# A change to a kernel

A Trainium2 kernel in Tile. Each change is traced through the code before it is run; then its result is given, and at the end why.

## The inputs

From the reference program:

~~~python
D_MODEL = 1024
BATCH = 1
SEQ = 1024
DEPTH = 1
D_RNN = 1024
N_LRU_BLOCKS = 16
LRU_BLOCK = D_RNN // N_LRU_BLOCKS
CONV_WIDTH = 4
LRU_C = 8.0
ATTN_GROUPS = ((128, 1), (512, 4), (2048, 16))
N_GROUPS = len(ATTN_GROUPS)
HEADS_PER_GROUP = 4
HEAD_DIM = 128
ATTN_WIDTH = N_GROUPS * HEADS_PER_GROUP * HEAD_DIM
ATTN_OUT_WIDTH = HEADS_PER_GROUP * HEAD_DIM
ROPE_DIM = HEAD_DIM // 4
ROPE_THETA = 500000.0
Q_BLOCK = 128
N_BRANCHES = 2
D_FF = ((8 * D_MODEL // 3 + 255) // 256) * 256
IN_WIDTH = 2 * D_RNN + 3 * ATTN_WIDTH + N_BRANCHES * D_MODEL
EPS = 1e-6
NEG = -1e30
kernel_name = "hawk_dilated_attn_hybrid_block"
_drawn_inputs = setup_inputs
def setup_inputs(seed: int = 0) -> dict:
    key = jax.random.key(seed)
    ks = jax.random.split(key, 24)
    f32 = jnp.float32
    def nrm(k, shape, fan_in):
        return jax.random.normal(k, shape, f32) * (fan_in ** -0.5)
    def gain(k):
        return 1.0 + 0.02 * jax.random.normal(k, (DEPTH, D_MODEL), f32)
    x = jax.random.normal(ks[0], (BATCH, SEQ, D_MODEL), f32)
    offset = jax.random.randint(ks[1], (BATCH, 1), 0, 4096, dtype=jnp.int32)
    positions = offset + jnp.arange(SEQ, dtype=jnp.int32)[None, :]
    u = jax.random.uniform(ks[2], (DEPTH, D_RNN), f32, 0.9, 0.999)
    a_base = u ** (1.0 / LRU_C)
    lru_lambda = jnp.log(a_base) - jnp.log1p(-a_base)
    return {
        "x": x,
        "positions": positions,
        "pre_mix_norm": gain(ks[3]),
        "w_in": nrm(ks[4], (DEPTH, D_MODEL, IN_WIDTH), D_MODEL),
        "conv_w": nrm(ks[5], (DEPTH, CONV_WIDTH, D_RNN), CONV_WIDTH),
        "conv_b": 0.01 * jax.random.normal(ks[6], (DEPTH, D_RNN), f32),
        "w_rg": nrm(ks[7], (DEPTH, N_LRU_BLOCKS, LRU_BLOCK, LRU_BLOCK), LRU_BLOCK),
        "b_rg": 0.01 * jax.random.normal(ks[8], (DEPTH, D_RNN), f32),
        "w_ig": nrm(ks[9], (DEPTH, N_LRU_BLOCKS, LRU_BLOCK, LRU_BLOCK), LRU_BLOCK),
        "b_ig": 0.01 * jax.random.normal(ks[10], (DEPTH, D_RNN), f32),
        "lru_lambda": lru_lambda,
        "w_lru_proj": nrm(ks[11], (DEPTH, D_RNN, D_MODEL), D_RNN),
        "w_attn_proj": nrm(ks[12], (DEPTH, ATTN_OUT_WIDTH, D_MODEL), ATTN_OUT_WIDTH),
        "w_out": nrm(ks[13], (DEPTH, D_MODEL, D_MODEL), D_MODEL),
        "post_mix_norm": gain(ks[14]),
        "pre_ffn_norm": gain(ks[15]),
        "w_ffn_gate": nrm(ks[16], (DEPTH, D_MODEL, D_FF), D_MODEL),
        "w_ffn_up": nrm(ks[17], (DEPTH, D_MODEL, D_FF), D_MODEL),
        "w_ffn_down": nrm(ks[18], (DEPTH, D_FF, D_MODEL), D_FF),
        "post_ffn_norm": gain(ks[19]),
    }
def setup_inputs(seed=0):
    import zlib
    import numpy as np
    out = dict(_drawn_inputs(seed))
    spreads = {}
    factors = {'b_rg': 8.0,
     'b_ig': 8.0,
     'post_mix_norm': 3.489,
     'pre_ffn_norm': 3.426,
     'post_ffn_norm': 4.918}
    for name, (base, spread) in spreads.items():
        noise = np.random.default_rng([zlib.crc32(name.encode()), seed]).standard_normal(out[name].shape)
        drawn = base * np.exp(spread * noise) if base else spread * noise
        out[name] = __import__('jax').numpy.asarray(drawn.astype(out[name].dtype))
    for name, factor in factors.items():
        out[name] = (out[name] * factor).astype(out[name].dtype)
    return out
~~~

## The kernel

This version passes the check below. Parts that the changes do not touch are left out, as marked.

~~~python
import math
from contextlib import ExitStack, contextmanager
import concourse.bass as bass
import concourse.tile as tile
from concourse import mybir
from concourse._compat import with_exitstack
F32 = mybir.dt.float32
F32R = mybir.dt.float32r
I32 = mybir.dt.int32
AF = mybir.ActivationFunctionType
OP = mybir.AluOpType
PSUM = bass.MemoryType.PSUM
DRAM = bass.MemoryType.DRAM
S = 1024
D = 1024
KT = D // 128
NT = S // 128
NH = 4
NG = 3
DFF = 2816
NF = DFF // 128
EPS = 1e-6
NEG = -1e30
LRU_C = 8.0
QSCALE = 128 ** -0.5
WARM = 16
PRE = 4
PRE1 = 2
W4 = 2
P1B = 2
HB = (0, 1, 10, 19)
STEPS = tuple((s.split()[0], int(s.split()[1])) for s in "s0 0,e0 2,s1 2,e1 3,st 3,s2 3,e2 5,w2 6,mg 5,w1 6,v0 7,m0 8,a0 8,a1 8,w0 10,a2 11,a3 12,a4 14,a5 14".split(","))
STEPS0 = tuple((s.split()[0], int(s.split()[1])) for s in "s0 -3,e0 -3,s1 -2,e1 -2,st 0,s2 -1,e2 -1,mg 1,w2 1,w1 1,m0 4,w0 5,v0 -1,a0 4,a1 4,a2 5,a3 8,a4 8,a5 8".split(","))
EP0 = 178
EARLYA = ((188, (-3,)),)
EARLYW = ((185, 0), (189, 1))
UT = 2
EARLYP = {6: (0,), 7: (1,)}
ORDER = [(s[0], int(s[1])) for s in "t6 h1 p2 p3 x5 h0 t7 x6 x4 h2 x7 h3".split()]
# ... lines 40 to 43 left out
V_CB, V_BR, V_BI, V_LAM, V_CW, V_GP, V_END = 0, 8, 16, 24, 32, 64, 72
C_ID, C_M, C_M2, C_INV, C_SGN, C_END = 0, 128, 384, 512, 513, 514
def two_pi_parts():
    import numpy as np
    c1 = np.floor(2 * np.pi * 2 ** 9) / 2 ** 9
    c2 = np.floor((2 * np.pi - c1) * 2 ** 22) / 2 ** 22
    c3 = 2 * np.pi - c1 - c2
    return float(c1), float(c2), float(c3)
@with_exitstack
def block(ctx, tc, a, out):
    nc = tc.nc
    V, A, G, T = nc.vector, nc.scalar, nc.gpsimd, nc.tensor
    const = ctx.enter_context(tc.tile_pool(name="const", bufs=1))
    sm = ctx.enter_context(tc.tile_pool(name="sm", bufs=2))
    wctx = ExitStack()
    wp = wctx.enter_context(tc.tile_pool(name="wp", bufs=3, reuse_waits="tile"))
    vctx = ExitStack()
    vp = vctx.enter_context(tc.tile_pool(name="vp", bufs=2, reuse_waits="tile"))
    xctx = ExitStack()
    xf = xctx.enter_context(tc.tile_pool(name="xf", bufs=1, reuse_waits="tile"))
    rctx = ExitStack()
    w0p = rctx.enter_context(tc.tile_pool(name="w0p", bufs=2, reuse_waits="tile"))
    sctx = ExitStack()
    sp = sctx.enter_context(tc.tile_pool(name="sp", bufs=1, reuse_waits="tile"))
    bp = None
    hctx = ExitStack()
    hp = hctx.enter_context(tc.tile_pool(name="hp", bufs=4, side="right", reuse_waits="tile"))
    pp = ctx.enter_context(tc.tile_pool(name="pp", bufs=8, space=PSUM))
    dp = ctx.enter_context(tc.tile_pool(name="dp", bufs=1, space=DRAM))
    def b4(name, dt=F32, shape=(128, 1024)):
        return bp.tile(list(shape), dt, name=name, tag="b4")
    def ps(name="ps"):
        return pp.tile([128, 512], F32, name=name, tag="ps")
    def f(t):
        return t.bitcast(F32)
    def split(src, hi, lo, he=None, le=None):
        if he is G:
            G.tensor_scalar(hi, src, 1.0, 0.0, op0=OP.mult, op1=OP.add)
        else:
            A.activation(hi, src, AF.Copy)
        (le or V).tensor_sub(lo, src, f(hi))
    last_ld = [None]
    def load(dst, src):
        if last_ld[0] is None:
            last_ld[0] = nc.sync.dma_start(dst, src)
        else:
            with tc.issue_after(last_ld[0].ins):
                last_ld[0] = nc.sync.dma_start(dst, src)
    def wraw(name="wraw", shape=(128, 1024)):
        return wp.tile(list(shape), F32, name=name, tag="wraw", bufs=2)
    def load_split(src, hi, lo, he=None, le=None, raw=None):
        raw = raw or wraw()
        load(raw, src)
        split(raw, hi, lo, he, le)
    def wunit(src, n=1024, he=None, le=None, raw=None):
        hi = wp.tile([128, n], F32R, name="whi", tag="whi")
        lo = wp.tile([128, n], F32R, name="wlo", tag="wlo")
        load_split(src, hi, lo, he, le, raw and raw("wr"))
        return hi, lo
    def h_tiles(name):
        ts = [hp.tile([128, 4, 1024], F32R, name=f"{name}{u}", tag="h16") for u in range(2)]
        return ts, [ts[k // 4][:, k % 4, :] for k in range(KT)]
    def mm3(o, terms, first=True, last=True):
        n = len(terms)
        for i, (lh, ll, rh, rl) in enumerate(terms):
            T.matmul(o, lh, rh, start=(first and i == 0), stop=False)
            T.matmul(o, lh, rl, start=False, stop=False)
            T.matmul(o, ll, rh, start=False, stop=(last and i == n - 1))
    def gain_bc(ap, name, eng=None, mk=None):
        t = (mk or b4)(name)
        (eng.dma_start if eng else load)(t, bass.AP(tensor=ap.tensor, offset=ap.offset, ap=[[0, 128], [1, D]]))
        return t
    warm = sm.tile([128, 1], F32, name="warm", bufs=1)
    V.memset(warm, 1.0)
    A.activation(warm, warm, AF.Sqrt)
    epsc = sp.tile([128, 1], F32, name="epsc")
    V.memset(epsc, EPS)
    gneg, gpos = (sp.tile([128, 8], F32, name=n) for n in ("gneg", "gpos"))
    wz = sp.tile([128, 640], F32R, name="wz")
    V.memset(f(wz), 0.0)
    ones = sp.tile([128, 128], F32, name="ones")
    V.memset(ones, 1.0)
    pw = ps("pw")
    def keep_warm(n):
        for i in range(n):
            T.matmul(pw, wz[:, 0:128], wz[:, 128:640], start=True, stop=True)
    keep_warm(WARM)
    A.dma_start(gpos, a["vecs"][:, V_GP:V_END])
    cst = const.tile([128, C_END], F32, name="cst")
    A.dma_start(cst, a["consts"])
    vec = const.tile([128, V_GP], F32, name="vec")
# ... lines 135 to 138 left out
    def vcol(base, i):
        return vec[:, base + i:base + i + 1]
    last_act = [None]
    last_dve = [None]
    last_rb = [None]
    def rstd_of(ss):
        v = sm.tile([128, 1], F32, name="rv", bufs=4)
        V.tensor_scalar(v, ss, 1.0 / D, EPS, op0=OP.mult, op1=OP.add)
        s = sm.tile([128, 1], F32, name="rs", bufs=4)
        last_act[0] = A.activation(s, v, AF.Sqrt)
        r = sm.tile([128, 1], F32, name="rr", bufs=4)
        V.reciprocal(r, s)
        q = sm.tile([128, 1], F32, name="rq", bufs=4)
        V.scalar_tensor_tensor(q, r, v, r, op0=OP.mult, op1=OP.mult)
        V.tensor_scalar(q, q, -0.5, 1.5, op0=OP.mult, op1=OP.add)
        o = sm.tile([128, 1], F32, name="ro", bufs=4)
        last_dve[0] = V.tensor_mul(o, r, q)
        return o
    def norm_rows(src, gain, xn=None):
        if xn is None:
            xn = b4("xn")
        ss = sm.tile([128, 1], F32, name="ss", bufs=4)
        A.activation(xn, src, AF.Square, accum_out=ss)
        V.scalar_tensor_tensor(xn, src, rstd_of(ss), gain, op0=OP.mult, op1=OP.mult)
        return xn
    def nat(t, g):
        if g == 0:
            return t
        if g == 1:
            return t.rearrange("p (n i r) -> p n r i", n=2, r=4)
        return t.rearrange("p (m j) -> p j m", j=8)
    def srt(t, g):
        if g == 0:
            return t
        if g == 1:
            return t.rearrange("p (n r i) -> p n r i", n=2, r=4)
        return t.rearrange("p (j m) -> p j m", j=8)
    def half_in(p, g):
        if g == 0:
            return p
        if g == 1:
            return p.rearrange("p (i r) -> p r i", r=4)
        return p.rearrange("p (m j) -> p j m", j=8)
    def half_out(t, g, u):
        if g < 2:
            v = t[:, 512 * u:512 * u + 512]
            return v if g == 0 else v.rearrange("p (r i) -> p r i", r=4)
        return t.rearrange("p (j m) -> p j m", j=8)[:, :, 64 * u:64 * u + 64]
    def w_terms(w, k_, xh, xl, u, base=0):
        wh, wl = w
        c = slice(512 * u, 512 * u + 512)
        return [(wh[:, base + 128 * k:base + 128 * k + 128], wl[:, base + 128 * k:base + 128 * k + 128],
                 xh[k][:, c], xl[k][:, c]) for k in range(k_)]
    class Quad:
        pool = up = X = None
        P1B, W4 = 2, 1
        NAMES = dict(P1="b11", P2="b21", P6="t2", P7="t3", P5="t1", P3="b22", P4="t4")
        w = None
        def __init__(self, src, out, start=None, done=None):
            self.src, self.out, self.start, self.done = src, out, start, done
        def unit(self, src, names):
            hi = wp.tile([128, 1024], F32R, name="whi", tag="whi")
            lo = wp.tile([128, 1024], F32R, name="wlo", tag="wlo")
            split(src, hi, lo)
            for s, n in enumerate(names):
                c = slice(512 * s, 512 * s + 512)
                self.w[n] = hi[:, c], lo[:, c]
        def raw(self, s, name=None):
            if name:
                raw = Quad.pool.tile([128, 1024], F32, name=name)
            else:
                raw = wp.tile([128, 1024], F32, name="wraw", tag="wraw", bufs=2)
            load(raw, self.src[s])
            return raw
        def pre(self, name=None):
            self.w = {}
            self.unit(self.raw(0, name), ("P1", "P2"))
        def prep(self):
            r0, r1 = self.raw(0), self.raw(1)
            lo_, hi_ = slice(0, 512), slice(512, 1024)
            sa = Quad.pool.tile([128, 1024], F32, name="sa")
            sb = Quad.pool.tile([128, 1024], F32, name="sb")
            G.tensor_add(sb[:, lo_], r1[:, lo_], r1[:, hi_])
            G.tensor_sub(sa[:, lo_], sb[:, lo_], r0[:, lo_])
            G.tensor_sub(sa[:, hi_], r0[:, lo_], r1[:, lo_])
            G.tensor_sub(sb[:, hi_], r0[:, hi_], sa[:, lo_])
            if self.w is None:
                self.w = {}
                self.unit(r0, ("P1", "P2"))
            self.unit(sa, ("P6", "P7"))
            self.unit(sb, ("P5", "P3"))
            h4 = Quad.pool.tile([128, 512], F32R, name="w4h", bufs=Quad.W4)
            l4 = Quad.pool.tile([128, 512], F32R, name="w4l")
            split(r1[:, hi_], h4, l4)
            self.w["P4"] = h4, l4
        def mm(self, p):
            bank = ps("pq")
            wh, wl = self.w[p]
            xh, xl = Quad.X[self.NAMES[p]]
            mm3(bank, [(wh[:, 128 * k:128 * k + 128], wl[:, 128 * k:128 * k + 128],
                        xh[:, k, :], xl[:, k, :]) for k in range(4)])
            return bank
        def start_mm(self):
            self.b = self.mm("P1"), self.mm("P2")
        def keep(self):
            self.p1 = Quad.pool.tile([128, 512], F32, name="p1", bufs=Quad.P1B)
            A.activation(self.p1, self.b[0], AF.Copy)
        def head(self):
            self.start_mm()
            self.keep()
        def first(self):
            if self.start:
                self.start()
            self.out(0, 0, self.b[1], self.p1)
        def body(self):
            def plus(bank, x):
                y = Quad.up.tile([128, 512], F32, name="uw", bufs=3)
                V.tensor_add(y, bank, x)
                return y
            u2 = plus(self.mm("P6"), self.p1)
            yield
            w = plus(self.mm("P5"), u2)
            yield
            self.out(0, 1, self.mm("P3"), w)
            yield
            bank = self.mm("P7")
            self.out(1, 1, bank, w)
            v = plus(bank, u2)
            yield
            self.out(1, 0, self.mm("P4"), v)
# ... lines 269 to 271 left out
    def run_quads(quads, pre, tick=None):
        quads[0].prep()
        for j in range(pre):
            quads[j].first()
        for j, q in enumerate(quads):
            if j + 1 < len(quads):
                quads[j + 1].prep()
            for _ in q.body():
                if tick:
                    tick()
            if pre <= j + 1 < len(quads):
                quads[j + 1].head()
                if tick:
                    tick()
                quads[j + 1].first()
                if tick:
                    tick()
    rtd = dp.tile([NG, 2, 16, S], F32, name="rtd")
    lv = const.tile([128, 6, 8], F32, name="lv")
# ... lines 291 to 297 left out
        V.tensor_scalar(s2, e, 2.0, None, op0=OP.add)
# ... lines 299 to 304 left out
        V.scalar_tensor_tensor(ac, ac, 1.0, s_, op0=OP.add, op1=OP.mult)
        V.scalar_tensor_tensor(c8, ac, 2.0, y, op0=OP.mult, op1=OP.add)
        V.tensor_scalar(c8, c8, LRU_C, None, op0=OP.mult)
        V.tensor_scalar(nc8, c8, -1.0, None, op0=OP.mult)
    VT = {}
    vd = dp.tile([2, NG, S, 256], F32, name="vd")
    def v_block(pr, g, u):
        if g == 0:
            return vd[pr, g, 512 * u:512 * u + 512].rearrange("(p t) n -> p t n", t=4)
        if g == 1:
            return vd[pr, g, 512 * u:512 * u + 512].rearrange("(i r) n -> i r n", r=4)
        return vd[pr, g].rearrange("(i r) n -> i r n", r=8)[:, 4 * u:4 * u + 4]
    hth, hTh = h_tiles("hth")
    htl, hTl = h_tiles("htl")
    LO, HI = slice(0, 512), slice(512, 1024)
    def xq(name, shape=(128, 1024)):
        return xf.tile(list(shape), F32, name=name, tag="x", bufs=10)
    X = [xq("x", (128, 2, 512)) for _ in range(10)]
    xt = dict(zip(((1, 2), (1, 3), (2, 0), (2, 1), (0, 0), (0, 1), (1, 0), (1, 1), (0, 2), (0, 3)), X))
    x2 = [xt[2, j] for j in range(2)]
    def pair(ts, j, h):
        return ts[j // 2][:, 2 * (j % 2):2 * (j % 2) + 2, 512 * h:512 * h + 512]
    def x_load(h, j):
        load(xt[h, j], a["xT"][256 * j:256 * j + 256, 512 * h:512 * h + 512].rearrange("(k p) n -> p k n", p=128))
    W0, R0, XN = [], [], []
    def w0_load(j):
        R0.append(wraw() if j < 2 else w0p.tile([128, 1024], F32, name="w0r", tag="w0r"))
        load(R0[j], a["w_v0"][j])
    def w0_split(j):
        if j < 3:
            hi = wp.tile([128, 1024], F32R, name="whi", tag="whi")
            lo = wp.tile([128, 1024], F32R, name="wlo", tag="wlo")
        else:
            hi = sp.tile([128, 1024], F32R, name="w0h")
            lo = sp.tile([128, 1024], F32R, name="w0l")
        for k, c in enumerate((LO, HI)):
            gk = gpos[:, 2 * j + k:2 * j + k + 1]
            G.tensor_scalar(hi[:, c], R0[j][:, c], gk, 1.0, op0=OP.mult, op1=OP.mult)
            last_dve[0] = V.scalar_tensor_tensor(lo[:, c], R0[j][:, c], gk, f(hi[:, c]), op0=OP.mult, op1=OP.subtract)
        W0.append([t.rearrange("p (k n) -> p k n", n=512) for t in (hi, lo)])
    def put(h, j):
        hi = pair(hth, j, h)
        last_act[0] = A.activation(hi, xt[h, j], AF.Copy)
        last_dve[0] = V.tensor_sub(pair(htl, j, h), xt[h, j], f(hi))
    def row_load(t):
        XN.append(sp.tile([128, 1024], F32, name="xn", bufs=4))
        load(XN[t], a["x"][128 * t:128 * t + 128, :])
    def squares(t, ss):
        sq = sp.tile([128, 1024], F32, name="sq")
        last_act[0] = A.activation(sq, XN[t], AF.Square, accum_out=ss[:, t % 4:t % 4 + 1])
    def rates(ss):
        s = sp.tile([128, 4], F32, name="rs4", bufs=2)
        last_act[0] = A.activation(s, ss, AF.Sqrt, bias=epsc, scale=1.0 / D)
        r = sp.tile([128, 4], F32, name="rr4", bufs=2)
        V.reciprocal(r, s)
        e = sp.tile([128, 4], F32, name="re4", bufs=2)
# ... lines 361 to 364 left out
        dg = sp.tile([128, 4, 128], F32, name="dg")
        for t in range(4):
            last_dve[0] = V.tensor_scalar(dg[:, t], ident, e[:, t:t + 1], None, op0=OP.mult)
        rb = ps("prb")
        last_rb[0] = T.matmul(rb, ones, dg.rearrange("p t n -> p (t n)"), start=True, stop=True)
        return r, rb
    def normed(h, j, rb):
        for k in range(2):
            x = xt[h, j][:, k]
            V.scalar_tensor_tensor(x, x, gneg[:, 2 * j + k:2 * j + k + 1], rb, op0=OP.mult, op1=OP.mult)
    def v0_mm(bk, h, j):
        def mm(k, t, i):
            c = slice(512 * h + 128 * t, 512 * h + 128 * t + 128)
            x, w = ((hTh, 0), (hTh, 1), (hTl, 0))[i]
            T.matmul(bk[t], x[k][:, c], W0[j][w][:, k % 2], start=(k == 0 and i == 0), stop=(k == KT - 1 and i == 2))
        if j == 0 and h == 0:
            for i in range(3):
                for k in range(2):
                    for t in range(4):
                        mm(k, t, i)
        else:
            for k in range(2 * j, 2 * j + 2):
                for t in range(4):
                    for i in range(3):
                        mm(k, t, i)
    def v0_out(bk, h, r):
        vs = sp.tile([128, 4, 512], F32, name="vs0")
        for t in range(4):
            A.activation(vs[:, t, :], bk[t], AF.Copy, scale=r[:, t:t + 1])
        for pr in range(2):
            G.dma_start(v_block(pr, 0, h), vs[:, :, 256 * pr:256 * pr + 256])
    def x_diffs(j):
        b11, b12, b21, b22 = (xt[h, 2 * u + j] for u in range(2) for h in range(2))
        V.tensor_sub(b11, b12, b11)
        V.tensor_sub(x2[j], b22, b11)
        V.tensor_sub(b21, b21, x2[j])
        V.tensor_sub(b12, b22, b12)
# ... lines 402 to 414 left out
    ss = [sp.tile([128, 4], F32, name=f"ss{h}") for h in range(2)]
    for j in range(4):
        if j == 0:
            w0_split(j)
            with tc.issue_after(last_dve[0].ins):
                put(0, j)
        else:
            with tc.issue_after(last_dve[0].ins):
                put(0, j)
                w0_split(j)
        if j < 3:
            v0_mm(bk0, 0, j)
    for t in range(4):
        squares(t, ss[0])
    r0, rb = rates(ss[0])
    with tc.issue_after(last_rb[0].ins):
        v0_mm(bk0, 0, 3)
# ... lines 432 to 441 left out
    v0_mm(bk1, 1, 0)
    r1, rb = rates(ss[1])
    with tc.issue_after(last_act[0].ins):
        v0_out(bk0, 0, r0)
    with tc.issue_after(last_rb[0].ins):
        v0_mm(bk1, 1, 1)
    v0_mm(bk1, 1, 2)
    v0_mm(bk1, 1, 3)
    with tc.issue_after(last_dve[0].ins):
        for j in range(4):
            normed(1, j, rb)
        for j in range(4):
            put(0, j)
    v0_out(bk1, 1, r1)
    sctx.close()
    tctx = ExitStack()
    tp = tctx.enter_context(tc.tile_pool(name="tp1", bufs=1, side="right", reuse_waits="tile"))
    X1 = {n: [tp.tile([128, 4, 512], F32R, name=f"{n}{s}1") for s in "hl"] for n in ("t1", "t3", "t4")}
    X1["b11"] = hth[0][:, :, LO], htl[0][:, :, LO]
    X1["t2"] = hth[0][:, :, HI], htl[0][:, :, HI]
    X1["b21"] = hth[1][:, :, LO], htl[1][:, :, LO]
    X1["b22"] = hth[1][:, :, HI], htl[1][:, :, HI]
    def x_split(n, src):
        for j in range(2):
            c = slice(2 * j, 2 * j + 2)
            A.activation(X1[n][0][:, c], src[j], AF.Copy)
            V.tensor_sub(X1[n][1][:, c], src[j], f(X1[n][0][:, c]))
    def x_sums(t, fl, x2c, X, names):
        c0 = slice(128 * t - 512, 128 * t - 384)
        c1 = slice(128 * t, 128 * t + 128)
        b11, b12 = fl[0][:, :, c0], fl[0][:, :, c1]
        b21, b22 = fl[1][:, :, c0], fl[1][:, :, c1]
        def put(n, src):
            if n in names:
                hi, lo = X[n][0][:, :, c0], X[n][1][:, :, c0]
                A.activation(hi, src, AF.Copy)
                V.tensor_sub(lo, src, f(hi))
        def diff(o, p, q):
            G.tensor_sub(o, p, q)
            return o
        put("t1", diff(b11, b12, b11))
        put("t2", diff(x2c, b22, b11))
        put("t4", diff(b21, b21, x2c))
        put("t3", diff(b12, b22, b12))
        put("b22", b22)
    def rope_tables():
        whole = [xq("rot") for _ in range(3)]
        pos_i, ang, nn, nh, tmp = (whole[i // 2][:, 384 * (i % 2):384 * (i % 2) + 384] for i in range(5))
        pos_i = pos_i.bitcast(I32)
        pos = a["positions"]
        A.dma_start(pos_i.rearrange("p (g n) -> p g n", g=NG),
                    bass.AP(tensor=pos.tensor, offset=pos.offset, ap=[[384, 8], [0, 16], [1, 384]]))
        V.tensor_copy(ang, pos_i)
        c1, c2, c3 = two_pi_parts()
        MAGIC = 1.5 * 2 ** 23
        V.tensor_scalar(ang, ang, cst[:, C_INV:C_INV + 1], None, op0=OP.mult)
        V.tensor_scalar(nn, ang, 1.0 / (2 * math.pi), MAGIC, op0=OP.mult, op1=OP.add)
        V.tensor_scalar(nn, nn, -MAGIC, None, op0=OP.add)
        V.tensor_scalar(nh, nn, 2.0 ** -11, MAGIC, op0=OP.mult, op1=OP.add)
        V.tensor_scalar(nh, nh, -MAGIC, 2.0 ** 11, op0=OP.add, op1=OP.mult)
        V.tensor_sub(tmp, nn, nh)
        for cc, parts in ((c1, (nh, tmp)), (c2, (nh, tmp)), (c3, (nn,))):
            for part in parts:
                V.scalar_tensor_tensor(ang, part, -cc, ang, op0=OP.mult, op1=OP.add)
        V.tensor_scalar(ang, ang, -math.pi, math.pi, op0=OP.max, op1=OP.min)
        V.scalar_tensor_tensor(tmp, ang, -1.0, ang, op0=OP.mult, op1=OP.min)
        V.tensor_scalar(tmp, tmp, math.pi / 2, None, op0=OP.add)
        A.activation(nn, ang, AF.Sin)
        A.activation(nh, tmp, AF.Sin)
        for s, src in ((0, nh), (1, nn)):
            for g in range(NG):
                G.dma_start(rtd[g, s].rearrange("f (b n) -> b f n", b=8), src[:, 128 * g:128 * g + 128])
    def v_mm(w, n):
        wh, wl = (t.rearrange("p (k n) -> p k n", n=256) for t in w)
        xh, xl = X1[n]
        bk = [ps("pv") for _ in range(2)]
        for q in range(4):
            mm3(bk[q // 2][:, 256 * (q % 2):256 * (q % 2) + 256],
                [(xh[:, k, 128 * q:128 * q + 128], xl[:, k, 128 * q:128 * q + 128], wh[:, k, :], wl[:, k, :])
                     for k in range(4)])
        return bk
    def v_split(src):
        hi = wp.tile([128, 1024], F32R, name="whi", tag="whi")
        lo = wp.tile([128, 1024], F32R, name="wlo", tag="wlo")
        A.activation(hi, src, AF.Copy)
        last_dve[0] = V.tensor_sub(lo, src, f(hi))
        return hi, lo
    def v_start(g):
        return [v_mm(wunit(a["w_v"][0, g - 1, u]), n) for u, n in enumerate(("b11", "b21"))]
    def v_raw(g):
        r = [None] * 5
        for n in (2, 3, 0, 4, 1):
            if g == 1:
                r[n] = xq("vr")
            elif n in (2, 3):
                r[n] = w0p.tile([128, 1024], F32, name="vr", tag="w0r")
            elif n == 1:
                r[n] = xq("vr")
            else:
                r[n] = wraw()
            if n < 4:
                load(r[n], a["w_v"][n // 2, g - 1, n % 2])
        return r
    def v_sums(r):
        a11, a12, a21, a22, s3 = r
        V.tensor_sub(s3, a11, a21)
        V.tensor_add(a21, a21, a22)
        V.tensor_sub(a11, a21, a11)
        last_dve[0] = V.tensor_sub(a12, a12, a11)
    def v_quad(g, b, nxt, r, late=()):
        def add2(name, bk, x, y=None):
            if y is None:
                y = xq(name)
            for n, c in enumerate((LO, HI)):
                V.tensor_add(y[:, c], bk[n], x[:, c])
            return y
        def out(pr, u, bk, x):
            t = vp.tile([128, 4, 256], F32, name="vs")
            add2(None, bk, x, t.rearrange("p q n -> p (q n)"))
            G.dma_start(vd[pr, g, 512 * u:512 * u + 512].rearrange("(q p) n -> p q n", p=128), t)
        a11, a12, a21, a22, s3 = r
        p1 = xq("vp1")
        for n, c in enumerate((LO, HI)):
            A.activation(p1[:, c], b[0][n], AF.Copy)
        out(0, 0, b[1], p1)
        late = list(late)
        def split_and(src):
            w = v_split(src)
            if late:
                late.pop(0)()
            return w
        u2 = add2("vu", v_mm(split_and(a11), "t2"), p1)
        w = add2("vw", v_mm(split_and(a21), "t1"), u2)
        out(0, 1, v_mm(split_and(a12), "b22"), w)
        bk = v_mm(v_split(s3), "t3")
        out(1, 1, bk, w)
        v = add2("vw", bk, u2)
        b2 = v_mm(v_split(a22), "t4")
        if nxt:
            nb = v_start(nxt)
        out(1, 0, b2, v)
        return nb if nxt else None
    b = v_start(2)
    r = v_raw(2)
    v_sums(r)
    x_diffs(0)
    x_diffs(1)
    x_split("t2", x2)
    put(1, 2)
    put(1, 3)
    def x_late(n, x):
        def go():
            with tc.issue_after(last_dve[0].ins):
                x_split(n, x)
        return go
    b = v_quad(2, b, 1, r, (x_late("t1", [xt[0, 0], xt[0, 1]]), x_late("t3", [xt[1, 0], xt[1, 1]]),
                            x_late("t4", [xt[0, 2], xt[0, 3]])))
    r = v_raw(1)
    v_sums(r)
    v_quad(1, b, None, r)
    rope_tables()
    kinds = {n: dp.tile([8, 128, S], F32, name=n + "d") for n in ("xr", "gr", "gl", "ga")}
    qkd = dp.tile([NG, NH, 2, 128, S], F32, name="qkd")
    ld = dp.tile([8, 128, S], F32, name="ld")
    def proj(w0, w1, fn, dst, g=0):
        def start():
            q.fb = [op1.tile([128, 1024], F32, name="fb", bufs=3) for _ in range(2)]
        def out(n, u, bank, add):
            t = q.fb[n]
            o = half_out(t, g, u)
            V.tensor_add(o, half_in(bank, g), half_in(add, g))
            if fn is not None:
                A.activation(o, o, fn)
        def done():
            for n in range(2):
                G.dma_start(dst[n], q.fb[n])
        q = Quad((w0, w1), out, start, done)
        return q
    def wpair(name, fn, i):
        k = {"xr": "w_xr", "gr": "w_gr", "gl": "w_g", "ga": "w_g"}[name]
        b = 2 * i + (8 if name == "ga" else 0)
        return proj(a[k][b], a[k][b + 1], fn, kinds[name][2 * i:2 * i + 2])
    q1 = []
    for i in range(4):
        q1 += [wpair("gr", AF.Gelu_apprx_tanh, i), wpair("xr", None, i)]
    for g in range(NG):
        for h in range(NH):
            q1.append(proj(a["w_q"][4 * g + h], a["w_k"][4 * g + h], None, qkd[g, h], g))
    for n in ("gl", "ga"):
        q1 += [wpair(n, AF.Sigmoid, i) for i in range(4)]
    Quad.X = X1
    def b2(name, dt=F32, shape=(128, 512)):
        return lp.tile(list(shape), dt, name=name, tag="b2")
    LW = {}
# ... lines 636 to 656 left out
    def lru_b(cb, u):
# ... lines 658 to 666 left out
        A.activation(at_, r, AF.Exp, scale=nc8[:, cb:cb + 1])
        A.activation(r, r, AF.Tanh, scale=c8[:, cb:cb + 1])
        A.activation(a2, at_, AF.Square)
        V.scalar_tensor_tensor(a2, a2, 1.0, r, op0=OP.add, op1=OP.mult)
# ... lines 671 to 677 left out
        V.tensor_tensor_scan(i, at_, i, 0.0, op0=OP.mult, op1=OP.add)
        if u == 0:
            c = LW[cb, "c"] = sm.tile([128, 1], F32, name="carry", bufs=4)
# ... lines 681 to 683 left out
    RT = {}
    def rotate_load(g, u):
        c = slice(512 * u, 512 * u + 512)
        t = RT[g, u] = [b2(n) for n in ("rq1", "rq2", "rcs", "rsn")]
        for i in range(2):
            load(t[i], qkd[g, :, :, 16 * i:16 * i + 16, c].rearrange("h s p n -> (h s) p n"))
        for i in range(2):
            load(t[2 + i], rtd[g, i, :, c].unsqueeze(0).broadcast_to([8, 16, 512]))
    def rotate(g, u):
        t1, t2, cs, sn = RT.pop((g, u))
        m1, m2 = b2("rm1"), b2("rm2")
        V.tensor_mul(m1, t2, sn)
        V.tensor_mul(m2, t1, sn)
        V.tensor_mul(t1, t1, cs)
        V.tensor_mul(t2, t2, cs)
        V.tensor_sub(t1, t1, m1)
        V.tensor_add(t2, t2, m2)
        c = slice(512 * u, 512 * u + 512)
        for i, t in enumerate((t1, t2)):
            G.dma_start(qkd[g, :, :, 16 * i:16 * i + 16, c].rearrange("h s p n -> (h s) p n"), t)
    def late_rates():
        with tc.issue_after(last_dve[0].ins):
            decay_rates()
# ... lines 707 to 715 left out
    clock = [0]
    def tick():
        clock[0] += 1
        for fn, args in todo.pop(clock[0], ()):
            fn(*args)
# ... lines 721 to 728 left out
    ap = actx.enter_context(tc.tile_pool(name="ap", bufs=2, reuse_waits="tile"))
    lp = lctx.enter_context(tc.tile_pool(name="lp", bufs=B2, reuse_waits="tile"))
    op1 = fctx.enter_context(tc.tile_pool(name="op1", bufs=1, side="right", reuse_waits="tile"))
    Quad.pool = Quad.up = fctx.enter_context(tc.tile_pool(name="qp", bufs=1, side="right", reuse_waits="tile"))
    QK = {}
    ep = None
    def fetch_qk(h, g):
        if (h, g) not in QK and h < NH:
            QK[h, g] = [ebuf("qk") for _ in range(2)]
            for s in range(2):
                load(QK[h, g][s], qkd[g, h, s])
    def ebuf(name):
        return ep.tile([128, 1024], F32, name=name, tag="e")
    PB = {}
    ST = {}
    def has_prev(g, tt):
        return (g == 0 and tt > 0) or (g == 1 and tt >= 4)
    def scores(h, g, i):
        fetch_qk(h, g)
        q, k = QK[h, g]
        if h not in ST:
            ST[h] = {"J": ap.tile([128, 2, 3, 8], F32, name="J")}
        if i == 0:
            ST[h]["mx", g] = ap.tile([128, 8], F32, name="mx", bufs=3)
            ST[h]["pb", g] = {}
        mx = ST[h]["mx", g]
        W = 128 if g == 2 else 256
# ... lines 756 to 782 left out
    def expo(h, g):
        J = ST[h]["J"]
        if g == 2:
            nm, dn = J[:, 0, 2, :], J[:, 1, 2, :]
        else:
            st = ap.tile([128, 2, 8], F32, name=f"st{g}")
# ... lines 789 to 801 left out
    def stats0(h):
        J = ST[h]["J"]
        p = ps("ptr")
        T.transpose(p[0:16, 0:128], ST[h][0].rearrange("p s t -> p (s t)"), ident)
        rw = ap.tile([16, 128], F32, name="rw", bufs=1)
        A.activation(rw, p[0:16, 0:128], AF.Copy)
        for s in range(2):
            A.dma_start(J[:, s, 0, :], rw[8 * s:8 * s + 8, :])
    def merge(h):
        J = ST[h]["J"]
        nM = ap.tile([128, 8], F32, name="nM")
        V.tensor_tensor(nM, J[:, 0, 0, :], J[:, 0, 1, :], op=OP.min)
        V.tensor_tensor(nM, nM, J[:, 0, 2, :], op=OP.min)
        e = ap.tile([128, 3, 8], F32, name="je")
        V.tensor_sub(e, nM[:, None, :].to_broadcast([128, 3, 8]), J[:, 0])
        A.activation(e, e, AF.Exp)
        w = ap.tile([128, 3, 8], F32, name="jw")
        V.tensor_mul(w, e, J[:, 1])
        z = ap.tile([128, 8], F32, name="jz")
# ... lines 821 to 824 left out
        rw = ap.tile([8, 128], F32, name="rwc", bufs=1)
        G.dma_start(rw, e[:, 0, :])
        c1 = ap.tile([128, 8], F32, name="cw1")
# ... lines 828 to 831 left out
    def merge0(h):
        p = ps("ptr")
        T.transpose(p[:, 0:8], ST[h]["c"][0], ident[0:8, 0:8])
        c0 = ap.tile([128, 8], F32, name="cw0")
        A.activation(c0, p[:, 0:8], AF.Copy)
        ST[h]["c"][0] = c0
    OT = {}
    def weigh(h, g):
        for tt in range(8):
            pbt = PB[h, g, tt]
            if g < 2 and not has_prev(g, tt):
                pbt = pbt[:, 128:]
            G.tensor_scalar(pbt, pbt, ST[h]["c"][g][:, tt:tt + 1], 1.0, op0=OP.mult, op1=OP.mult)
    def values(pr, g, u):
        if (pr, g, u) not in VT:
            VT[pr, g, u] = rbuf("vt", "r0" if g == 2 or (g == 1 and u) else "r2").rearrange("p (t n) -> p t n", n=256)
            load(VT[pr, g, u], v_block(pr, g, u))
        return VT[pr, g, u]
    def attend(h):
# ... lines 851 to 863 left out
        late = None
        for job in jobs + [None]:
            if job is not None:
# ... lines 867 to 871 left out
                pts = ptp.tile([128, 512], F32, name="pts")
# ... lines 873 to 896 left out
    def at(c, fn, *args):
        plan.setdefault(c, []).append((fn, args))
    def run(gen, n):
        for _ in range(n):
            next(gen, None)
    def after(c):
        for fn, args in plan.pop(c, ()):
            fn(*args)
    for h in range(NH):
        g = attend(h)
        steps = dict(
            s0=[(scores, h, 0, i) for i in range(4)] + [(fetch_qk, h, 1)], e0=[(expo, h, 0)],
            s1=[(scores, h, 1, i) for i in range(4)] + [(fetch_qk, h, 2)], e1=[(expo, h, 1)],
            st=[(stats0, h)], s2=[(scores, h, 2, i) for i in range(2)] + [(fetch_qk, h + 1, 0)],
            e2=[(expo, h, 2)], mg=[(merge, h)], w2=[(weigh, h, 2)], w1=[(weigh, h, 1)],
            m0=[(merge0, h)], w0=[(weigh, h, 0)], v0=[(values, h // 2, u, v) for u in (2, 1, 0) for v in range(2)])
        for n in range(6):
            steps[f"a{n}"] = [(run, g, 2 if n < 5 else 4)]
        for n, t in STEPS if h else STEPS0:
            for fn, *args in steps[n]:
                at(t + HB[h], fn, *args)
    for j in range(PRE1):
        q1[j].keep()
    def open_ep():
        nonlocal ep
        lctx.close()
        ep = ectx.enter_context(tc.tile_pool(name="ep", bufs=6, reuse_waits="tile"))
    todo.setdefault(EP0, []).append((open_ep, ()))
    YL = {}
    def yl_weights(nb):
        YL[nb] = wunit(a["w_lp"][nb])
# ... lines 928 to 931 left out
    run_quads(q1, PRE1, tick)
# ... lines 933 to 937 left out
    bp = bctx.enter_context(tc.tile_pool(name="bp", bufs=B4, reuse_waits="tile"))
    ptp = bctx.enter_context(tc.tile_pool(name="ptp", bufs=3, reuse_waits="tile"))
    hctx = ExitStack()
    rp = hctx.enter_context(tc.tile_pool(name="rp", bufs=1, side="right", reuse_waits="tile"))
    def rbuf(name, tag, dt=F32):
        return rp.tile([128, 1024], dt, name=name, tag=tag, bufs=4)
    lraw = [rbuf("lraw", "r0") for _ in range(4)]
    lTh = [rbuf("lTh", "r1", F32R) for _ in range(4)]
    lraw += [rbuf("lraw", "r2") for _ in range(4)]
    lTl = [rbuf("lTl", "r3", F32R) for _ in range(4)]
    lTh += [b4("lTh", F32R) for _ in range(4)]
    lTl += [b4("lTl", F32R) for _ in range(4)]
    m1d = dp.tile([KT, 128, S], F32, name="m1d")
    mixd = dp.tile([KT, 128, S], F32, name="mixd")
    x1d = dp.tile([S, D], F32, name="x1d")
    def yl_fetch(nb):
        if nb < KT:
            if nb not in YL:
                YL[nb] = wunit(a["w_lp"][nb])
            YL[nb] = YL[nb], b4("mix")
            load(YL[nb][1], kinds["gl"][nb])
    def yl_chain(nb, u, half):
        w, mx = YL[nb]
        c = slice(512 * u, 512 * u + 512)
        if half == 0:
            YL["p"] = ps("py")
        py = YL["p"]
        mm3(py, w_terms(w, KT, lTh, lTl, u)[4 * half:4 * half + 4], half == 0, half == 1)
        if half:
            V.tensor_mul(mx[:, c], py, mx[:, c])
            if u:
                G.dma_start(m1d[nb], mx)
# ... lines 970 to 999 left out
            py = ps("py")
# ... lines 1001 to 1008 left out
    xp_ = right.enter_context(tc.tile_pool(name="xp_", bufs=1, side="right", reuse_waits="tile"))
    XB = {n: [xp_.tile([128, 4, 512], F32R, name=f"{n}{s}") for s in "hl"] for n in ("b11", "b21")}
    h2ctx = ExitStack()
    h2p = h2ctx.enter_context(tc.tile_pool(name="h2p", bufs=1, side="right", reuse_waits="tile"))
    h2f = [h2p.tile([128, 4, 1024], F32, name=f"h2f{u}") for u in range(2)]
    wo = []
    G0 = 2
    def post_norm(bk, gain, resid, dst=None):
        y = b4("y")
        s2 = sm.tile([128, 2], F32, name="ss2", bufs=4)
        for n in range(2):
            A.activation(y[:, 512 * n:512 * n + 512], bk[n], AF.Square, accum_out=s2[:, n:n + 1])
        ss = sm.tile([128, 1], F32, name="ss", bufs=4)
# ... lines 1022 to 1032 left out
    XN = {}
    def e_post(t, bk):
        xt = ebuf("xt2")
        load(xt, a["x"][128 * t:128 * t + 128, :])
        y = post_norm(bk, gpm, xt)
        G.dma_start(x1d[128 * t:128 * t + 128, :], y)
        xn = None
        if t >= NT - 2:
            xn = wp.tile([128, 1024], F32, name="xnw", tag=("whi", "wlo")[t % 2])
        XN[t] = norm_rows(y, gpre, xn)
# ... lines 1043 to 1056 left out
    def mix_split(src, shape):
        hi = wp.tile(shape, F32R, name="mhi", tag="whi")
        lo = wp.tile(shape, F32R, name="mlo", tag="wlo")
        load_split(src, hi, lo, raw=wraw("mraw", shape))
        return hi, lo
    FO = {}
    def hidden(i):
        def start():
            FO[i] = op.tile([128, 4, 512], F32, name="fo", bufs=2)
        def gate(n, u, bank, add):
            g = FO[i][:, 2 * n + u, :]
            V.tensor_add(g, bank, add)
            A.activation(g, g, AF.Silu)
        def up(n, u, bank, add):
            g = FO[i][:, 2 * n + u, :]
            ut = op.tile([128, 512], F32, name="ut", bufs=UT)
            V.tensor_add(ut, bank, add)
            G.tensor_mul(g, g, ut)
        def sums():
            g = FO[i]
            s = op.tile([128, 3, 512], F32, name="fs", bufs=1)
            G.tensor_add(s[:, 0], g[:, 1], g[:, 3])
            G.tensor_sub(g[:, 1], g[:, 0], g[:, 1])
            G.tensor_sub(s[:, 1], s[:, 0], g[:, 0])
            G.tensor_sub(s[:, 2], g[:, 2], s[:, 1])
            G.dma_start(fd[i, :, 0:4], g)
            G.dma_start(fd[i, :, 4:7], s)
# ... lines 1084 to 1086 left out
    quads = [q for i in range(NF // 2) for q in hidden(i)]
    def pre(j):
        quads[j].pre((None, None, None, None)[j])
    banks = {t: [ps("pe"), ps("pe")] for t in range(G0)}
# ... lines 1091 to 1103 left out
    def mix_tile(t):
        return mix_split(mixd[:, :, 128 * t:128 * t + 128].rearrange("k p n -> p k n"), [128, KT, 128])
    nxt = [mix_tile(G0), mix_tile(G0 + 1)]
# ... lines 1107 to 1126 left out
    tp = left.enter_context(tc.tile_pool(name="tp", bufs=1, reuse_waits="tile"))
    fp = left.enter_context(tc.tile_pool(name="fp", bufs=1, reuse_waits="tile"))
    for n in ("t2", "t3", "t1", "b22", "t4"):
        XB[n] = [tp.tile([128, 4, 512], F32R, name=f"{n}{s}") for s in "hl"]
    Quad.pool, Quad.X, Quad.P1B, Quad.W4 = fp, XB, PRE, 2
    fd = dp.tile([NF // 2, 128, 7, 512], F32, name="fd")
    def x_cols(t):
        x2 = fp.tile([128, 512], F32, name="x2", bufs=2).rearrange("p (k n) -> p k n", k=4)
        x_sums(t, h2f, x2, XB, XB)
# ... lines 1136 to 1139 left out
    op = octx.enter_context(tc.tile_pool(name="op", bufs=1, side="right", reuse_waits="tile"))
    Quad.up = op
    run_quads(quads, PRE)
    LAST = 2
    LOOK = 2
    EARLY = 1
    NP = NF // 2
    GROUPS = [(0,)] + [(i, i + 1) for i in range(1, NP, 2)]
    def down(bk, t, i, w):
        ts = slice(128 * t, 128 * t + 128)
        ah, al, bh, bl = w
        o = bk[t]
        T.matmul(o, ah[:, ts], bh, start=(i == 0), stop=False)
        T.matmul(o, ah[:, ts], bl, start=False, stop=False)
        T.matmul(o, al[:, ts], bh, start=False, stop=(i == NP - 1))
    def four():
        return [ps("pd") for _ in range(4)]
    banks = four()
    for i in range(EARLY):
        raw = wp.tile([128, 1024], F32, name="wraw", tag="wraw", bufs=2)
        load(raw[:, LO], fd[i, :, 0])
        load(raw[:, HI], a["w_dn"][256 * i:256 * i + 128, LO])
        hi = wp.tile([128, 1024], F32R, name="whi", tag="whi")
        lo = wp.tile([128, 1024], F32R, name="wlo", tag="wlo")
# ... lines 1164 to 1170 left out
    yp = ctx.enter_context(tc.tile_pool(name="yp", bufs=1, reuse_waits="tile"))
    gl = ctx.enter_context(tc.tile_pool(name="gl", bufs=1, reuse_waits="tile"))
    ys = [[yp.tile([128, 1024], F32, name=f"y{u}{t}") for t in range(4)] for u in range(2)]
    gpf = yp.tile([128, 1024], F32, name="gpf")
    ya, yb = ys
    W = {}
    def w_down(g, odd, c):
        n = len(GROUPS[g])
        if (g, odd) not in W:
            W[g, odd] = gl.tile([128, n, 1024], F32, name="wd", tag=("we", "wo")[odd], bufs=len(GROUPS))
        r = 256 * GROUPS[g][0]
        load(W[g, odd][:, :, c], a["w_dn"][r:r + 256 * n, c].rearrange("(g o p) c -> o p g c", o=2, p=128)[odd])
    def fop(src, name, n):
        hi = gl.tile([128, n, 512], F32R, name=name + "h", tag=name + "h", bufs=LOOK + 1)
        lo = gl.tile([128, n, 512], F32R, name=name + "l", tag=name + "l", bufs=LOOK + 1)
        split(src, hi, lo)
        return hi, lo
    def operands(p, g):
        i, n = GROUPS[g][0], len(GROUPS[g])
        ar = gl.tile([128, n, 512], F32, name="ar", tag="ar", bufs=2)
# ... lines 1191 to 1209 left out
    def square(y, n):
        c = slice(512 * n, 512 * n + 512)
        q = gl.tile([128, 512], F32, name="sq", tag="sq", bufs=2)
        A.activation(q, y[:, c], AF.Square, accum_out=SS[id(y)][:, n:n + 1])
    def gained(u, t, n):
        c, co = (slice(512 * k, 512 * k + 512) for k in (n, n ^ u))
        G.tensor_mul(ys[u][t][:, c], ys[u][t][:, c], gpf[:, co])
    def scale(u, t):
        s2 = SS[id(ys[u][t])]
        ss = sm.tile([128, 1], F32, name="ss", bufs=4)
        V.tensor_add(ss, s2[:, 0:1], s2[:, 1:2])
        RS[u, t] = rstd_of(ss)
    def finish(u, t):
        y = ys[u][t]
        tk = slice(512 * u + 128 * t, 512 * u + 128 * t + 128)
        xt = x1r.pop(0)
        r = RS[u, t]
        for n in range(2):
            c = slice(512 * n, 512 * n + 512)
            co = slice(512 * (n ^ u), 512 * (n ^ u) + 512)
            V.scalar_tensor_tensor(y[:, c], y[:, c], r, xt[:, co], op0=OP.mult, op1=OP.add)
            (nc.sync, A)[n].dma_start(out[tk, co], y[:, c])
    x1r = []
    def load_x1(q):
        x = gl.tile([128, 2, 1024], F32, name="x1r", tag="we", bufs=len(GROUPS))
        load(x, x1d[256 * q:256 * q + 256, :].rearrange("(g p) c -> p g c", p=128))
        x1r.extend(x[:, k] for k in range(2))
    SS, RS = {}, {}
    for y in ya + yb:
        SS[id(y)] = yp.tile([128, 2], F32, name="ssg", bufs=8)
# ... lines 1240 to 1264 left out
    BLOCK = {"P1": 0, "P2": 2, "P3": 6, "P6": 5, "P7": 1, "P5": 4, "P4": 3}
    steps = [(p, g) for p in BLOCK for g in range(EARLY if p == "P1" else 0, len(GROUPS))]
    ops = {}
    def fetch(n):
        if n < len(steps):
            ops[steps[n]] = operands(*steps[n])
# ... lines 1271 to 1300 left out
def _lay_out(i):
# ... lines 1302 to 1304 left out
    def nblocks(w):
        k, n = w.shape
        return np.ascontiguousarray(
            w.reshape(k // 128, 128, n // 128, 128).transpose(2, 1, 0, 3).reshape(n // 128, 128, k))
    def cols(v):
        return v.reshape(8, 128).T
    def token_orders(p):
        g1 = p.reshape(2, 128, 4).transpose(0, 2, 1)
        g2 = p.reshape(128, 8).T
        return np.ascontiguousarray(np.stack([v.reshape(8, 128) for v in (p, g1, g2)], axis=1))
# ... lines 1315 to 1352 left out
    c[:, C_INV] = np.tile(inv, 8)
    c[:, C_SGN] = np.tile(np.repeat(np.array([-1.0, 1.0], f32), 16), 4)
    o["consts"] = c
    return o
def INV_FREQ(np):
    return np.array([1, 0.440366596, 0.193922743, 0.0853971019, 0.0376060307, 0.0165604409, 0.00729266461, 0.00321144611, 0.00141421356, 0.000622772437, 0.000274248188, 0.000120769735, 5.31829573e-05, 2.34199997e-05, 1.03133852e-05, 4.54167048e-06], np.float32)
def kernel(**inputs):
# ... lines 1360 to 1366 left out
    for name, v in _lay_out(inputs).items():
        arrays[f"in_{name}"] = v
        args[name] = nc.dram_tensor(f"in_{name}", v.shape, _mybir.dt.from_np(v.dtype), kind="ExternalInput").ap()
    out = nc.dram_tensor("out", (S, D), _mybir.dt.float32, kind="ExternalOutput").ap()
# ... lines 1371 to 1375 left out
~~~

## The check

Each version is built for the chip and then run in the instruction-level simulator with its race detector on. The run must end, and the outputs must be finite and agree with the reference within bounds. A version can fail by a data race, a semaphore race, a deadlock, NaN or inf, wrong values, a read of memory that it has not written, or a refusal by the build. The simulator fills memory that was never written with NaN and refuses most reads of bytes that still belong to an earlier tile. Tile gives a tile its slot at its first write; tiles of one tag take their slots in the order in which the code first writes them, while other ready work may be reordered; a deadlock over slots is found when the kernel is built.

## Change 1, to the kernel above

~~~diff
--- before.py
+++ after.py
@@ -213,15 +213,16 @@
         def pre(self, name=None):
             self.w = {}
             self.unit(self.raw(0, name), ("P1", "P2"))
-        def prep(self):
+        def prep(self, first=None):
             r0, r1 = self.raw(0), self.raw(1)
             lo_, hi_ = slice(0, 512), slice(512, 1024)
             sa = Quad.pool.tile([128, 1024], F32, name="sa")
             sb = Quad.pool.tile([128, 1024], F32, name="sb")
-            G.tensor_add(sb[:, lo_], r1[:, lo_], r1[:, hi_])
-            G.tensor_sub(sa[:, lo_], sb[:, lo_], r0[:, lo_])
-            G.tensor_sub(sa[:, hi_], r0[:, lo_], r1[:, lo_])
-            G.tensor_sub(sb[:, hi_], r0[:, hi_], sa[:, lo_])
+            E = first or G
+            E.tensor_add(sb[:, lo_], r1[:, lo_], r1[:, hi_])
+            E.tensor_sub(sa[:, lo_], sb[:, lo_], r0[:, lo_])
+            E.tensor_sub(sa[:, hi_], r0[:, lo_], r1[:, lo_])
+            E.tensor_sub(sb[:, hi_], r0[:, hi_], sa[:, lo_])
             if self.w is None:
                 self.w = {}
                 self.unit(r0, ("P1", "P2"))
@@ -269,8 +270,8 @@
             if self.done:
                 self.done()
             yield
-    def run_quads(quads, pre, tick=None):
-        quads[0].prep()
+    def run_quads(quads, pre, tick=None, first=None):
+        quads[0].prep(first)
         for j in range(pre):
             quads[j].first()
         for j, q in enumerate(quads):
@@ -393,12 +394,11 @@
             A.activation(vs[:, t, :], bk[t], AF.Copy, scale=r[:, t:t + 1])
         for pr in range(2):
             G.dma_start(v_block(pr, 0, h), vs[:, :, 256 * pr:256 * pr + 256])
-    def x_diffs(j):
-        b11, b12, b21, b22 = (xt[h, 2 * u + j] for u in range(2) for h in range(2))
-        V.tensor_sub(b11, b12, b11)
-        V.tensor_sub(x2[j], b22, b11)
-        V.tensor_sub(b21, b21, x2[j])
-        V.tensor_sub(b12, b22, b12)
+    def x_diff(n):
+        for j in range(2):
+            b11, b12, b21, b22 = (xt[h, 2 * u + j] for u in range(2) for h in range(2))
+            o, p, q = dict(t1=(b11, b12, b11), t2=(x2[j], b22, b11), t4=(b21, b21, x2[j]), t3=(b12, b22, b12))[n]
+            last_dve[0] = V.tensor_sub(o, p, q)
     for j in range(4):
         x_load(0, j)
         w0_load(j)
@@ -465,7 +465,7 @@
         for j in range(2):
             c = slice(2 * j, 2 * j + 2)
             A.activation(X1[n][0][:, c], src[j], AF.Copy)
-            V.tensor_sub(X1[n][1][:, c], src[j], f(X1[n][0][:, c]))
+            last_dve[0] = V.tensor_sub(X1[n][1][:, c], src[j], f(X1[n][0][:, c]))
     def x_sums(t, fl, x2c, X, names):
         c0 = slice(128 * t - 512, 128 * t - 384)
         c1 = slice(128 * t, 128 * t + 128)
@@ -510,7 +510,7 @@
         A.activation(nh, tmp, AF.Sin)
         for s, src in ((0, nh), (1, nn)):
             for g in range(NG):
-                G.dma_start(rtd[g, s].rearrange("f (b n) -> b f n", b=8), src[:, 128 * g:128 * g + 128])
+                (A if s else nc.sync).dma_start(rtd[g, s].rearrange("f (b n) -> b f n", b=8), src[:, 128 * g:128 * g + 128])
     def v_mm(w, n):
         wh, wl = (t.rearrange("p (k n) -> p k n", n=256) for t in w)
         xh, xl = X1[n]
@@ -530,7 +530,7 @@
         return [v_mm(wunit(a["w_v"][0, g - 1, u]), n) for u, n in enumerate(("b11", "b21"))]
     def v_raw(g):
         r = [None] * 5
-        for n in (2, 3, 0, 4, 1):
+        for n in (2, 0, 3, 4, 1):
             if g == 1:
                 r[n] = xq("vr")
             elif n in (2, 3):
@@ -546,9 +546,10 @@
         a11, a12, a21, a22, s3 = r
         V.tensor_sub(s3, a11, a21)
         V.tensor_add(a21, a21, a22)
-        V.tensor_sub(a11, a21, a11)
-        last_dve[0] = V.tensor_sub(a12, a12, a11)
-    def v_quad(g, b, nxt, r, late=()):
+        last_dve[0] = V.tensor_sub(a11, a21, a11)
+    def v_sum4(r):
+        V.tensor_sub(r[1], r[1], r[0])
+    def v_quad(g, b, nxt, r, late=(), w1=None):
         def add2(name, bk, x, y=None):
             if y is None:
                 y = xq(name)
@@ -570,7 +571,7 @@
             if late:
                 late.pop(0)()
             return w
-        u2 = add2("vu", v_mm(split_and(a11), "t2"), p1)
+        u2 = add2("vu", v_mm(w1 or split_and(a11), "t2"), p1)
         w = add2("vw", v_mm(split_and(a21), "t1"), u2)
         out(0, 1, v_mm(split_and(a12), "b22"), w)
         bk = v_mm(v_split(s3), "t3")
@@ -583,23 +584,34 @@
         return nb if nxt else None
     b = v_start(2)
     r = v_raw(2)
-    v_sums(r)
-    x_diffs(0)
-    x_diffs(1)
-    x_split("t2", x2)
-    put(1, 2)
-    put(1, 3)
-    def x_late(n, x):
-        def go():
-            with tc.issue_after(last_dve[0].ins):
-                x_split(n, x)
-        return go
-    b = v_quad(2, b, 1, r, (x_late("t1", [xt[0, 0], xt[0, 1]]), x_late("t3", [xt[1, 0], xt[1, 1]]),
-                            x_late("t4", [xt[0, 2], xt[0, 3]])))
+    x_diff("t1")
+    x_diff("t2")
+    with tc.issue_after(last_dve[0].ins):
+        v_sums(r)
+    with tc.issue_after(last_dve[0].ins):
+        x_split("t2", x2)
+    with tc.issue_after(last_dve[0].ins):
+        w1 = v_split(r[0])
+    with tc.issue_after(last_dve[0].ins):
+        x_split("t1", [xt[0, 0], xt[0, 1]])
+        put(1, 2)
+        x_diff("t3")
+        put(1, 3)
+    def late_t3():
+        with tc.issue_after(last_dve[0].ins):
+            v_sum4(r2)
+            x_split("t3", [xt[1, 0], xt[1, 1]])
+    def late_t4():
+        with tc.issue_after(last_dve[0].ins):
+            x_diff("t4")
+            x_split("t4", [xt[0, 2], xt[0, 3]])
+    r2 = r
+    b = v_quad(2, b, 1, r, (late_t3, late_t4), w1)
     r = v_raw(1)
     v_sums(r)
+    v_sum4(r)
+    rope_tables()
     v_quad(1, b, None, r)
-    rope_tables()
     kinds = {n: dp.tile([8, 128, S], F32, name=n + "d") for n in ("xr", "gr", "gl", "ga")}
     qkd = dp.tile([NG, NH, 2, 128, S], F32, name="qkd")
     ld = dp.tile([8, 128, S], F32, name="ld")
@@ -929,7 +941,7 @@
         todo.setdefault(c, []).append((yl_weights, (nb,)))
     for n, (fn, args) in enumerate(EARLYA):
         todo.setdefault(fn, []).append((after, args))
-    run_quads(q1, PRE1, tick)
+    run_quads(q1, PRE1, tick, V)
     assert not todo
     fctx.close()
     tctx.close()
~~~

### Trace

1. Inventory, in the diff's order.
   - `prep(first)`: the four sums into `sa`, `sb` run on `E = first or G`.
   - `run_quads(..., first=None)` hands it to `quads[0].prep`.
   - `x_diffs(j)` becomes `x_diff(n)`, one Strassen difference over both `j`, setting `last_dve`.
   - `x_split` sets `last_dve`.
   - The six `rtd` writes move from G to `nc.sync` (s=0) and A (s=1).
   - `v_raw` loops in order 2, 0, 3, 4, 1 (tags `x`, `w0r`, `wraw`).
   - `v_sums` loses its last line to `v_sum4`.
   - `v_quad` takes `w1`.
   - The driver reorders differences, splits and puts with `issue_after`, and `rope_tables()` moves before `v_quad(1, ...)`.
   - `run_quads(q1, PRE1, tick, V)`.

2. `prep` on V. For `q1[0]` the operands are F32 SBUF tiles starting at partition 0, with no output overlapping its own inputs. The values match: `sb[lo]=r1lo+r1hi`, `sa[lo]=sb[lo]-r0lo`, `sa[hi]=r0lo-r1lo`, `sb[hi]=r0hi-sa[lo]`. V reads its own `sb[lo]` in the next instruction, and the Trainium skill says a same-engine read after write on this engine needs a semaphore. Tile generates those from tile accesses, and these are all tile accesses. `V` lands in parameter `first`; `quads[j].first()` is an attribute, so nothing is shadowed. The second caller `run_quads(quads, PRE)` leaves `first=None` and keeps G.

3. Do the differences still see the right old values? With `b11=xt[0,j]`, `b12=xt[1,j]`, `b21=xt[0,2+j]`, `b22=xt[1,2+j]`, the old order was t1, t2, t4, t3. The new code order is t1, t2, t3, t4. t3 is `b12=b22-b12`. Its old `b12` is needed by t1 only, which comes earlier. t4 is `b21-x2` and touches neither `b12` nor `b11`. t2 reads the new `b11`, as before. Both `j` trips use disjoint tiles. Values are equal.

4. Are the X1 operands written before their matmuls? `X1["t2"]` is `hth[0]` HI, written by `x_split("t2", x2)` before `v_quad`. t1 is split after `w1`. b22 is `hth[1]` HI, written by `put(1, 2)` and `put(1, 3)`; these read `b22`, which no difference changes. Inside `v_quad`, the truthy tuple in `w1 or split_and(a11)` skips one `split_and`, so `late` is not popped there. `split_and(a21)` pops `late_t3`, and `split_and(a12)` pops `late_t4`. Both list entries are used, and `v_mm(..., "t3")` and `v_mm(..., "t4")` come later in the code. Overwriting `hth[0]` HI after `v0_mm(bk1, 1, ·)` is a tracked write after read.

5. Is `a12` complete when split? `late_t3` runs `v_sum4(r2)`, i.e. `r[1] -= r[0]`, after `v_split(a21)` and before `split_and(a12)` reads it. `r[0]` holds `a21-a11` from `v_sums` by then, as the old line used. `r2` is bound before the call. For g=1, `v_sum4(r)` directly follows `v_sums(r)`. The first product's `w1 = v_split(r[0])` also comes after `v_sums`. No stale operand.

6. Tag `x`, 10 slots, taking the harshest case of strict rotation. Tile 11 is `r[1]` and takes `xt[1,2]`. Its readers are t2, `put(1, 2)` and t3, all placed before `v_quad`. Could those wait for `r[1]`? Their `issue_after` chain is t2, `v_sums` (r[0], r[2], r[3] and scratch r[4]), the t2 split, the `w1` split, then the t1 split/put/t3. None reads `r[1]`, because its subtraction was moved out. Had it stayed in `v_sums`, the new chain would have closed a cycle.

7. Tile 12 `vp1` takes `xt[1,3]`, free after t3 and `put(1, 3)`. Tile 13 `vu` takes `x2[0]`, which now lives until `late_t4`, although `vu` is written earlier in the code. Does t4 need `vu`? Its NoSync edge is to the subtraction of `v_split(a12)`. That needs `v_sum4` (load of `r[1]`, slot released by t3) and `whi`/`wlo` slots. No edge leads to `add2("vu", ...)`, so V can be scheduled with t4 first. Tile 14 `vw` takes `x2[1]` likewise; tile 15 takes `xt[0,0]`, free after the t1 split.

8. `whi`/`wlo`, bufs=3: the order is W0[0..2], two from `v_start(2)`, `w1`, a21, a12, s3, a22. `w1` needs W0[2], freed by `v0_mm(bk1, 1, 2)`. a21 and a12 need the `v_start(2)` matmuls. s3 needs `w1` freed by the t2 product, which needs two PSUM banks and no `vu` slot. The t4 difference in step 7 precedes s3, so no loop forms here.

9. PSUM tag `ps`, 8 banks: `v_start(2)` holds 4, t2 2, t1 2. The b22 product takes banks freed by the `vp1` copies and `out(0, 0, ...)`, which need tile 12 only. If `vu` waits for t4, nothing on the path to t4 needs a ninth bank.

10. `wraw`, 2 slots: after the two of `v_start(2)` come `r[0]` and then `r[4]`. `v_start(1)` reuses `r[0]` after `v_sum4` and `r[4]` after `v_split(s3)`. The load chain has `r[1]` ahead of those loads, so `v_sum4` can finish first. `w0r` still sees 2 then 3.

11. `v_raw(1)`: tiles 16 to 20 take `xt[0,1]`, `xt[1,0]`, `xt[1,1]`, `xt[0,2]`, `xt[0,3]`, released by the t1, t3 and t4 splits. `rope_tables` then takes 21 to 23, the slots of the old `r[1]`, `vp1` and `vu`. `v_quad(1)` takes 24 to 27: old `w`, old `v`, then `r[2]` and `r[0]` of the same quad. `w` there follows the a21 split and `v` follows the a11 split and `v_sum4`. No tile waits on itself.

12. `rtd` writes: F32 to F32, from SBUF to DRAM, with no cast and no accumulate, so the Trainium skill's restrictions on the hardware-generated path are not touched. `positions` already loads on A with a similar 8 by 16 split. Regions `[g, s]` are disjoint. `rotate_load` reads the DRAM tile `rtd`, so Tile adds completion waits across queues. For their data, the sync writes wait only for the `Sin` results, which need no later load. `rot` halves are written before reads.

13. `last_dve` afterwards: `late_rates` uses it. `v_quad(1)` still ends with `v_split`, so its target is unchanged. `decay_rates` is left out and is not guessed at. The one remaining unknown is a call of `x_diffs` in an omitted line; both printed calls are replaced.

14. Weighing. Values, coverage and slot orders all close, and no new operand is illegal. The riskiest access is `vu` taking an `x2` slot that now lives until `late_t4`. It closes because `x_diff("t4")` hangs only on `v_split(a12)` and `v_sum4(r2)`, neither of which needs `vu`. The forecast is a pass, with a slot deadlock as the main residual risk.

Verdict before the run: it passes the check (chance of passing: 86 in 100).

### Result

The version deadlocked.

~~~text
DeadlockException: Deadlock detected!
Tile x_127 (needed by I-629, InstTensorTensor from kernel.py::401) is waiting for a slot of tag 'x' (without tag= or offset=, a tile's tag is its name) of pool 'xf' (bufs=10); all of that tag's slots are held by vr_624, x_124, x_125, x_126, x_128, x_129, x_130, x_131, x_132, x_133.
If the tiles on a line above must be live at the same time, raise bufs= for their tag or give some of them another tag.
  line 1383, in kernel: with _tile.TileContext(nc) as tc:
~~~

## Trying a fix

`x_127` is the fourth tile of `X`, so `x2[1]`; line 401 is the subtraction in `x_diff`. Eight `xt` tiles are loaded earlier, but the two `x2` tiles are first written by `x_diff("t2")`. `v_raw(2)` stands before it, so its `r[1]`, `vr_624`, takes the ninth slot and `x2[0]`, `x_126`, the tenth. Step 6 wrongly counted `r[1]` as tile 11. The old code also wrote eleven, but its t3 and `put(1, 2)` could run before `x2[1]`. Now `issue_after` queues `v_sums`, the splits, `put(1, 2)` and t3 behind the waiting subtraction, so no slot is freed. One repair lets both `x2` tiles be written before `r[1]`: moving `v_raw(2)` below t2 does so and keeps the new chain and buffer count.

~~~diff
--- before.py
+++ after.py
@@ -584,7 +584,7 @@
         return nb if nxt else None
     b = v_start(2)
-    r = v_raw(2)
     x_diff("t1")
     x_diff("t2")
+    r = v_raw(2)
     with tc.issue_after(last_dve[0].ins):
         v_sums(r)
~~~

Both `x2` tiles take slots nine and ten, and `r[1]` becomes the eleventh tile. Its load can take `xt[0, 0]` after the t1 split; that split needs `r[0]`, `r[2]`, `r[3]` and `r[4]`, but not `r[1]`. `xt[0, 1]`, `xt[1, 2]` and `xt[1, 3]` then serve `vp1`, `vu` and `vw`. The load now waits longer in the load order, yet nothing before its release needs a later load. A hidden second fault in the moved `rope_tables` or `rtd` writes remains possible; a pass is likely. Chance of passing: 82 in 100.

The patched version passed the check.

The run confirms that moving `r = v_raw(2)` below both differences ends the deadlock, and no second fault showed; the patched version was not run on a chip. That `xt[0, 0]` is the slot taken was not shown. The patch cures the fault and keeps the whole change. It gives up the early start of the load of `r[1]`, which now has to wait for a released slot.

## Why change 1 failed

The rule, from the check's text: a tile takes its slot at its first write, not at its `tile()` call. Some slot must be able to come free without waiting for a write that still lacks one. Before the change, `put(1, 2)` was outside any `issue_after`. After `x_diffs(0)` it was the one remaining reader of `xt[1, 2]`, so it could go ahead of `x_diffs(1)` and free a slot.

On a chip. The build stops while the instructions are being ordered, so no program exists and nothing reaches a chip.

The trace in hindsight. Step 6 went wrong at "Tile 11 is `r[1]` and takes `xt[1,2]`." It counted the ten `xq` calls in `X` as ten slots taken, although the two `x2` tiles have no write before t2.

The step then asked whether the `issue_after` chain reads `r[1]`. The question to ask was whether the chain starts at a write that itself waits for a slot. The printed chain shows it: `last_dve[0]` is the second t2 subtraction when `v_sums` is fenced, and t3 and the `V.tensor_sub` of each put lie three fences further on. The fences hold only the instructions on V, but a slot comes free only after all uses of its tile.

Step 6's last sentence gives the wrong reason for the failing version: there `r[1]` already has its slot, so its subtraction in `v_sums` would not have waited for one. The slot assignments in steps 7 and 11 rest on the same count, and step 14's "slot orders all close" falls with them. Step 14 kept a slot deadlock as residual risk but named `vu` against `late_t4`, which the message does not report.

In the patched version `r[1]` does come eleventh, and then it matters that its subtraction was moved out of `v_sums`. The equal values found in step 3 stand.

To carry over. When a change adds `issue_after` fences around tiles of a full tag, number the tiles by first write rather than by `tile()` call. Then, for each one beyond `bufs`, check that the remaining uses of some tile that holds a slot do not wait, by a fence or by their data, for that very write.
